# A change to a kernel

A Trainium2 kernel in raw Bass. Each change is traced through the code before it is run; then its result is given, and at the end why.

## The inputs

From the reference program:

~~~python
D_MODEL = 1024
BATCH = 1
SEQ = 512
DEPTH = 1
DEC_BATCH = 8
DEC_SEQ = 4
PAST_LEN = 1024
PAGE_SIZE = 128
EPS = 1e-6
NEG_INF = -1e30
FORCE_SCORE = 1e4
GDN_HEADS = 4
GDN_DK = 128
GDN_DV = 128
GDN_CONV = 4
GDN_CHUNK = 64
NSA_HEADS = 8
NSA_KV_HEADS = 2
NSA_HD = 64
NSA_GROUP = NSA_HEADS // NSA_KV_HEADS
CMP_BLOCK = 32
SEL_BLOCK = 64
SEL_TOPK = 16
WINDOW = 512
SEL_QBLOCK = 64
WIN_QBLOCK = 128
N_KV_STREAMS = 4
REL_BUCKETS = 32
REL_MAX_DIST = 2048
PEER_HEADS = 8
PEER_NKEYS = 128
PEER_EXPERTS = PEER_NKEYS * PEER_NKEYS
PEER_QDIM = 128
PEER_TOPK = 16
PEER_TBLOCK = 256
GDN_QK = GDN_HEADS * GDN_DK
GDN_V = GDN_HEADS * GDN_DV
GDN_CONV_CH = 2 * GDN_QK + GDN_V
NSA_Q = NSA_HEADS * NSA_HD
NSA_KV = NSA_KV_HEADS * NSA_HD
MIX_WIDTH = GDN_V + NSA_Q
OFF_CONV = 0
OFF_Z = OFF_CONV + GDN_CONV_CH
OFF_B = OFF_Z + GDN_V
OFF_A = OFF_B + GDN_HEADS
OFF_NQ = OFF_A + GDN_HEADS
OFF_NKV = OFF_NQ + NSA_Q
OFF_NWIN = OFF_NKV + N_KV_STREAMS * NSA_KV
~~~

The reference program's inputs, by name, type and shape:

~~~text
x_prompt: float32 [1, 512, 1024]
x_sample: float32 [8, 4, 1024]
cache_nsa_kv: float32 [1, 80, 128, 4, 2, 64]
page_table: int32 [8, 8]
state_win_kv: float32 [1, 8, 512, 2, 2, 64]
state_conv: float32 [1, 8, 3, 1536]
state_gdn: float32 [1, 8, 4, 128, 128]
norm1: float32 [1, 1024]
w_in: float32 [1, 1024, 3360]
gdn_conv_w: float32 [1, 4, 1536]
gdn_a_log: float32 [1, 4]
gdn_dt_bias: float32 [1, 4]
gdn_norm: float32 [1, 128]
nsa_q_norm: float32 [1, 64]
nsa_k_norm: float32 [1, 3, 64]
rel_bias: float32 [32, 8]
w_o: float32 [1, 1024, 1024]
norm2: float32 [1, 1024]
peer_wq: float32 [1, 1024, 1024]
peer_subkeys: float32 [1, 8, 2, 128, 64]
peer_u: float32 [1, 16384, 1024]
peer_v: float32 [1, 16384, 1024]
~~~

## The kernel

This version passes the check below. Parts that the changes do not touch are left out, as marked.

~~~python
from contextlib import ExitStack
import math
import numpy as np
import concourse.bass as bass
from concourse import mybir
F32 = mybir.dt.float32
BF16 = mybir.dt.bfloat16
U32 = mybir.dt.uint32
I32 = mybir.dt.int32
ALU = mybir.AluOpType
ACT = mybir.ActivationFunctionType
AX = mybir.AxisListType
P = 128
D_MODEL = 1024
KD = D_MODEL // P
SEQ = 512
DEC_BATCH = 8
DEC_SEQ = 4
NSAMP = DEC_BATCH * DEC_SEQ
TOK = SEQ + NSAMP
TILES = SEQ // P + 1
ROWS = [P] * (TILES - 1) + [NSAMP]
EPS = 1e-6
NEG = -1e30
GH = 4
CONV_CH = 1536
CT = CONV_CH // P
TAPS = 4
# ... lines 29 to 32 left out
CS = TAPS - 1 + DEC_SEQ
# ... lines 34 to 36 left out
        self.eng, self.sem, self.n = eng, sem, 0
# ... lines 38 to 43 left out
class scope:
    def __init__(self, nc, ctx, tag, side="left", light=False):
        self.nc, self.ctx, self.tag, self.sems, self.side, self.light = nc, ctx, tag, [], side, light
        ctx.callback(self.close)
    def sb(self, name, shape, dtype=F32):
        return self.ctx.enter_context(self.nc.sbuf_tensor(f"{self.tag}_{name}", shape, dtype, side=self.side))
    def ps(self, name, shape, dtype=F32):
        return self.ctx.enter_context(self.nc.psum_tensor(f"{self.tag}_{name}", shape, dtype))
    def sem(self, name):
        self.sems.append(self.nc.alloc_semaphore(f"{self.tag}_{name}"))
        return self.sems[-1]
    def close(self):
        if self.sems:
            self.nc.clear_and_free_semaphores(self.sems)
            self.nc.all_engine_barrier(sem_only=self.light)
def project_stage(nc, I, O, S):
    with ExitStack() as ctx:
# ... lines 61 to 67 stand in the diff
        sq = a.sb("sq", [P, TILES])
        ms = a.sb("ms", [P, TILES])
        rt = a.sb("rt", [P, TILES])
        rstd = a.sb("rstd", [P, TILES])
        tp = [a.ps(f"tp{i}", [P, 4, P]) for i in range(2)]
        acc = [a.ps(f"acc{i}", [P, 512]) for i in range(4)]
        accs = [a.ps(f"accs{i}", [P, 512]) for i in range(2)]
        HALF = TOK // 2
# ... lines 76 to 127 left out
        def _(dve):
            def normalise(m):
# ... lines 130 to 134 left out
                dve.reciprocal(rstd[0:r, m:m + 1], rt[0:r, m:m + 1]).then_inc(rstd_ok, 1)
                dve.wait_ge(rstd_ok, m + 1)
                if m == 0:
                    dve.wait_ge(gain_in, 16)
                dve.scalar_tensor_tensor(out=xs[0:r, m % 2, :], in0=x[0:r, m % 2, :],
                                         scalar=rstd[0:r, m:m + 1], in1=gain[0:r, :],
                                         op0=ALU.mult, op1=ALU.mult).then_inc(xs_ok, 1)
# ... lines 142 to 148 stand in the diff
                if kind == "t" and c == 0 and m + 1 < TILES:
                    normalise(m + 1)
                if kind == "t" and j % 2 == 1:
                    dve.wait_ge(mm_ok, j + 1)
                    n = min(512, COLS - c)
                    dve.tensor_copy(S.h_tok[0:ROWS[m], m, c:c + n],
                                    acc[j % 4][0:ROWS[m], 0:n]).then_inc(out_v, 1)
# ... lines 156 to 165 left out
        def _(pe):
# ... lines 167 to 179 left out
            for j, (kind, m, c) in enumerate(jobs):
# ... lines 181 to 184 left out
                if kind == "t":
                    n = min(512, COLS - c)
                    pe.wait_ge(tp_used, 2 * m + 2)
# ... lines 188 to 194 stand in the diff
                    n = c // 4
                    if c % 4 == 0:
                        pe.wait_ge(wc_in[n % 2], 16 * (n // 2 + 1))
                    if c >= 2:
# ... lines 199 to 207 stand in the diff
SAMPLE_LEVELS = int(math.log2(DEC_SEQ))
# ... lines 209 to 307 left out
        tailc_ok, tail_T, tailr_ok, stored = (a.sem(n) for n in ("tailc_ok", "tail_T", "tailr_ok", "stored"))
# ... lines 309 to 394 left out
def delta_stage(nc, I, O, S):
    NP = TILES - 1
    SM = TILES - 1
    QS = P ** -0.5
    with ExitStack() as ctx:
# ... lines 400 to 408 left out
        gl = a.sb("gl", [P, NP, GH])
# ... lines 410 to 416 stand in the diff
        bc = lambda x, r, n: x.unsqueeze(2).to_broadcast([r, GH, n])
        hb = lambda x, r, n: x.unsqueeze(1).to_broadcast([r, GH, n])
# ... lines 419 to 421 left out
        flat, at = S.conv_in[:, :, :].rearrange("p c w -> p (c w)"), DEC_BATCH * GH * P
# ... lines 423 to 425 left out
        small_in, s0_in, stored = a.sem("small_in"), a.sem("s0_in"), a.sem("stored")
        dv_chain, pl_chain, ac_chain = a.sem("dv_chain"), a.sem("pl_chain"), a.sem("ac_chain")
        (nrm_e, root_ok, gates_in, exp_ok, g_ok, gc_mm, gc_ok, egc_ok, fac_ok) = (a.sem(n) for n in (
            "nrm_e", "root_ok", "gates_in", "exp_ok", "g_ok", "gc_mm", "gc_ok", "egc_ok", "fac_ok"))
# ... lines 430 to 434 left out
        (kd_ok, ks_mm, r_ok, vn_mm, vn_sb, ds_mm, st_ok, o1_ok, o_ok, yq_ok, ss_ok) = (a.sem(n) for n in (
            "kd_ok", "ks_mm", "r_ok", "vn_mm", "vn_sb", "ds_mm", "st_ok", "o1_ok", "o_ok", "yq_ok", "ss_ok"))
        (x_ok, kdx_ok, sds_mm, sst_ok, rst_ok, zg_ok, og_ok, ogT_mm, og_out) = (a.sem(n) for n in (
            "x_ok", "kdx_ok", "sds_mm", "sst_ok", "rst_ok", "zg_ok", "og_ok", "ogT_mm", "og_out"))
        items = [(lv, m) for lv in range(1, LEVELS) for m in (range(TILES) if lv < SAMPLE_LEVELS else range(NP))]
        before = [max([i for i in range(q) if items[i][1] == items[q][1]], default=None) if q else None
                  for q in range(len(items))]
# ... lines 442 to 573 left out
        def _(act):
# ... lines 575 to 604 left out
            for n, m in enumerate(scan):
# ... lines 606 to 609 left out
                act.activation(Y[0:r, n % 2, :, :], pb[2][0:r, :, :], ACT.Copy).then_inc(vn_sb, 1)
                act.wait_ge(o_ok, n + 1)
# ... lines 612 to 617 left out
            act.activation(v["rst"][:, :, :], v["ss"][:, :, :], ACT.Sqrt).then_inc(rst_ok, 1)
# ... lines 619 to 625 stand in the diff
            pool.memset(kx[:, :, :, :], 0.0).then_inc(x_ok, 1)
# ... lines 627 to 812 left out
NH = 8
HD = 64
# ... lines 815 to 825 left out
SEQS = 2
# ... lines 827 to 835 left out
    rows = np.concatenate([np.asarray(rel), np.full((1, NH), NEG, np.float32)]).astype(np.float32)
    at = buckets()
# ... lines 838 to 841 left out
    bias_p = laid(h, d, d >= 0).reshape(P, NH * SEQ)
# ... lines 843 to 845 left out
    bias_s = laid(h, d, d >= 0)
    c = np.arange(WIN)[None, :]
    d = WIN + t - c
    return dict(bias_p=bias_p, bias_s=bias_s, bias_w=laid(h, d, d <= WIN))
def keys_stage(nc, I, O, S, scratch):
    NG = 18
    W = NG * HD
    with ExitStack() as ctx:
        a = scope(nc, ctx, "ky")
        gq, gk = a.sb("gq", [P, HD]), a.sb("gk", [P, 3, HD])
        gain = a.sb("gain", [P, NG, HD])
# ... lines 857 to 862 left out
# ... lines 863 to 869 stand in the diff
# ... lines 870 to 873 left out
# ... lines 874 to 882 stand in the diff
            for t in range(DEC_SEQ):
                sp.dma_start(scratch["gates"][t], S.gates[t:NSAMP:DEC_SEQ, TILES - 1, :]).then_inc(gate_out, 16)
            sp.wait_ge(gate_out, 16 * DEC_SEQ)
            for t in range(DEC_SEQ):
# ... lines 887 to 893 stand in the diff
                sp.dma_start(O["kv_rows_prompt"][0, 0, rows].rearrange("t s g d -> t (s g d)"),
                             S.h_tok[:, m, C_KV:C_WIN]).then_inc(stored, 16)
                sp.dma_start(O["win_prompt"][0, 0, rows].rearrange("t s g d -> t (s g d)"),
                             S.h_tok[:, m, C_WIN:C_G]).then_inc(stored, 16)
            sp.wait_ge(hn_ok, TILES)
            sp.dma_start(O["kv_rows_sample"][0].rearrange("b t s g d -> (b t) (s g d)"),
                         S.h_tok[0:NSAMP, TILES - 1, C_KV:C_WIN]).then_inc(stored, 16)
# ... lines 901 to 908 stand in the diff
            dve.wait_ge(gains_in, 32)
            step(dve.memset(gain[:, :, :], 1.0))
# ... lines 911 to 916 left out
            dve.wait_ge(gex_ok, 2)
# ... lines 918 to 1028 left out
def attend_prompt_stage(nc, I, O, S, ex, m, n0, n1):
    nk, nb, nt = (m + 1) * P, 4 * (m + 1), m + 1
    at = lambda i: n0 + int((n1 - n0) * i / (NH + 2))
    with ExitStack() as ctx:
        a = scope(nc, ctx, f"a{m}", light=True)
        lg = a.sb("lg", [P, 2, 2, nk])
# ... lines 1035 to 1041 stand in the diff
        p_s = [a.ps(f"p_s{i}", [P, SEQ]) for i in range(2)]
        p_t = [a.ps(f"p_t{i}", [P, 4, P]) for i in range(2)]
# ... lines 1044 to 1046 left out
        c_mm, c_lg, c_e, c_ok, ct_mm, ct_ok, cpv_mm, c_out, o_ok, oT_mm = (a.sem(n) for n in (
# ... lines 1048 to 1055 left out
        def _(sp):
            if m == 0:
                sp.dma_start(table[:, :], I["page_table"].rearrange("b n -> (b n)").unsqueeze(0)
# ... lines 1059 to 1065 stand in the diff
        def _(pool):
# ... lines 1067 to 1071 left out
        def _(pe):
            def scores(h):
                g, j = h // PH, h % PH
                rows = slice(g * HD, (g + 1) * HD)
# ... lines 1076 to 1125 left out
        def _(dve):
            step = Chain(dve, chain)
            if m == 0:
                dve.wait_ge(table_in, 16)
                dve.wait_ge(row_ok, 1)
# ... lines 1131 to 1136 stand in the diff
            l = lc[:, :, 0:nb]
# ... lines 1138 to 1141 left out
            dve.tensor_tensor(l, l, mc[:, :].unsqueeze(2).to_broadcast([P, NH, nb]), ALU.subtract).then_inc(c_lg, 1)
# ... lines 1143 to 1151 left out
            def copy_turned(h):
# ... lines 1153 to 1156 left out
                dve.tensor_copy(pt[:, h % 2, 1, :, :], p_t[1][:, 0:nt, :]).then_inc(t_ok, 1)
# ... lines 1158 to 1161 left out
            step(dve.tensor_scalar(cf[:, 2, :], sm[:, 2, :], 1e-30, None, ALU.max))
# ... lines 1163 to 1169 stand in the diff
                    logits(i)
# ... lines 1171 to 1174 left out
            dve.wait_ge(pv_mm, NH)
            dve.wait_ge(e_ok, 2 * NH)
# ... lines 1177 to 1179 left out
            for br in range(2):
                last = dve.tensor_tensor(oc[:, br, :, :], p_o[br][:, :, :],
                                         cf[:, br, :].unsqueeze(2).to_broadcast([P, NH, HD]), ALU.mult)
# ... lines 1183 to 1189 stand in the diff
            l = lc[:, :, 0:nb]
# ... lines 1191 to 1193 left out
            act.activation(pct[:, :], p_t[0][:, 1, :], ACT.Copy).then_inc(ct_ok, 1)
            def exps(h):
                act.wait_ge(nm_ok, h + 1)
                for br in range(2):
                    act.activation(lg[:, h % 2, br, :], lg[:, h % 2, br, :], ACT.Exp,
                                   bias=nm[:, h, br:br + 1], accum_out=sm[:, br, h:h + 1]).then_inc(e_ok, 1)
            def copy_turned(h):
# ... lines 1201 to 1205 left out
                act.activation(pt[:, h % 2, 0, :, :], p_t[0][:, 0:nt, :], ACT.Copy).then_inc(t_ok, 1)
            for i in range(NH + 2):
# ... lines 1208 to 1210 left out
                if 1 <= i <= NH:
# ... lines 1212 to 1218 stand in the diff
    NQB, GROUPS_OF = SEQS, DEC_BATCH // SEQS
    R = 32 * NQB
# ... lines 1221 to 1224 left out
    at = lambda bb, i: n0 + int((n1 - n0) * (bb + i) / GROUPS_OF)
    with ExitStack() as ctx:
# ... lines 1227 to 1243 left out
        p_t = [a.ps(f"p_t{i}", [P, 4, P]) for i in range(2)]
# ... lines 1245 to 1249 left out
        s_mm, c_mm, c_lg, c_e, pn_ok, imp_mm, nm_ok, e_ok, pv_mm, o_ok = (a.sem(n) for n in (
            "s_mm", "c_mm", "c_lg", "c_e", "pn_ok", "imp_mm", "nm_ok", "e_ok", "pv_mm", "o_ok"))
# ... lines 1252 to 1276 left out
        def _(pe):
# ... lines 1278 to 1300 left out
            for bb in range(GROUPS_OF):
# ... lines 1302 to 1333 left out
                for b in range(NQB):
                    rows = slice(32 * b, 32 * b + 32)
# ... lines 1336 to 1346 left out
                pe.wait_ge(o_ok, bb + 1)
                pe.transpose(p_t[0][:, 0, 0:R], o2[:, :], S.ident[0:R, 0:R]).then_inc(a_mm, 1)
                ex.pe(pe, at(bb, 1))
# ... lines 1350 to 1355 stand in the diff
                                       S.other_seq[0:R, 0:NQB].unsqueeze(2).to_broadcast([R, NQB, DEC_SEQ]),
                                       S.bias_s[0:R, PAST:PAST + DEC_SEQ].unsqueeze(1)
# ... lines 1358 to 1423 left out
        def _(act):
            for bb in range(GROUPS_OF):
                ex.act(act, at(bb, 0.3))
                act.wait_ge(c_lg, bb + 1)
                act.activation(lc[:, :], lc[:, :], ACT.Exp, bias=nm[:, 0:1], accum_out=sm[:, 0:1]).then_inc(c_e, 1)
                ex.act(act, at(bb, 0.45))
                act.wait_ge(nm_ok, bb + 1)
                act.activation(ls[:, :], ls[:, :], ACT.Exp, bias=nm[:, 1:2], accum_out=sm[:, 1:2]).then_inc(e_ok, 1)
                act.activation(lw[:, :], lw[:, :], ACT.Exp, bias=nm[:, 2:3], accum_out=sm[:, 2:3]).then_inc(e_ok, 1)
                ua = A_USES * bb
                act.wait_ge(a_mm, ua + 1)
                act.activation(pts[:, 0:4, :], p_t[0][:, :, 0:R], ACT.Copy).then_inc(a_ok, 1)
                act.wait_ge(a_mm, ua + 2)
# ... lines 1437 to 1447 stand in the diff
            act.wait_ge(a_ok, A_USES * GROUPS_OF)
            act.sem_inc(ex.mixed, 1)
PEERS = 8
KEYS = 128
TOPK = 16
PICKS = PEERS * TOPK
FAR = -3e38
# ... lines 1455 to 1463 stand in the diff
        self.I, self.O, self.S = I, O, S
        a = scope(nc, ctx, "ex", side="right", light=True)
        self.uv = a.sb("uv", [P, SLOTS, 2 * D_MODEL])
        self.xn = a.sb("xn", [P, 2, D_MODEL])
        self.hres = a.sb("hres", [P, 2, D_MODEL])
# ... lines 1469 to 1472 left out
        self.dots, self.ge = (a.sb(n, [P, 2, BATCH]) for n in ("dots", "ge"))
# ... lines 1474 to 1480 stand in the diff
        self.dot_ok, self.ge_ok, self.w_ok, self.diag_ok, self.v_used, self.y_ok = (a.sem(n) for n in (
            "dot_ok", "ge_ok", "w_ok", "diag_ok", "v_used", "y_ok"))
# ... lines 1483 to 1490 stand in the diff
        m = min(n // P, TILES - 1)
# ... lines 1492 to 1500 left out
    def last(self, m):
# ... lines 1502 to 1569 left out
    def act(self, act, upto):
        for n in range(self.n_act, upto):
            b = n // BATCH
            if n < UNITS and n % BATCH == BATCH - 1:
                act.wait_ge(self.dot_ok, BATCH * (b + 1))
                if b >= 2:
                    act.wait_ge(self.w_ok, b - 1)
                act.activation(self.ge[:, b % 2, :], self.dots[:, b % 2, :], ACT.Gelu).then_inc(self.ge_ok, 1)
            j = n - D_LAG
            if 0 <= j < UNITS and not self.on_dve(j):
                m, k = self.tile(j)
                i = sum(not self.on_dve(i) for i in range(j))
                act.wait_ge(self.w_ok, j // BATCH + 1)
                if i == 0:
                    act.wait_ge(self.spread_ok, 1)
                if i >= D_SLOTS:
                    act.wait_ge(self.v_used, i - D_SLOTS + 1)
                r = ROWS[m]
                shape = self.S.ident[:, :] if m < TILES - 1 else self.spread[:, :]
                act.activation(self.diag[:, i % D_SLOTS, 0:r], shape, ACT.Copy,
                               scale=self.w[:, j // BATCH % 4, j % BATCH:j % BATCH + 1]).then_inc(self.diag_ok, 1)
        self.n_act = max(upto, self.n_act)
    def pe(self, pe, upto):
        for n in range(self.n_pe, upto):
            j = n - C_LAG
            if 0 <= j < UNITS and not self.on_dve(j):
                m, k = self.tile(j)
                ours = [i for i in range(self.last(m) - self.size(m), self.last(m)) if not self.on_dve(i)]
                r, s = ROWS[m], j % SLOTS
                i = sum(not self.on_dve(i) for i in range(j))
                pe.wait_ge(self.diag_ok, i + 1)
                pe.wait_ge(self.uv_in[s], 16 * (j // SLOTS + 1))
                if j == ours[0] and m >= 1:
                    pe.wait_ge(self.y_ok, m)
                for half in range(2):
                    c = D_MODEL + half * 512
                    mm = pe.matmul(self.out[0:r, half, :], self.diag[:, i % D_SLOTS, 0:r],
                                   self.uv[:, s, c:c + 512], start=(j == ours[0]), stop=(j == ours[-1]))
                mm.then_inc(self.v_used, 1)
        self.n_pe = max(upto, self.n_pe)
    def weights(self, sp, upto):
        for c in range(self.n_ring, min(upto, CHUNKS * TILES)):
            k, s = c % CHUNKS, c % W_SLOTS
            w = self.I["w_o"][0] if k < KD else self.I["peer_wq"][0]
            if c >= W_SLOTS:
                sp.wait_ge(self.ring_used, c - W_SLOTS + 1)
            sp.dma_start(self.ring[:, s, :], w[k % KD * P:(k % KD + 1) * P, :]).then_inc(self.ring_in[s], 16)
# ... lines 1617 to 1620 left out
    def store(self, sp, m):
        dst = self.O["y_prompt"][0, m * P:(m + 1) * P, :] if m < TILES - 1 else \
            self.O["y_sample"].rearrange("b t d -> (b t) d")
        sp.wait_ge(self.y_ok, m + 1)
# ... lines 1625 to 1638 stand in the diff
        n0 = n1
    return out
SHARE = shares()
def route_stage(nc, I, O, S, ex, m, n0, n1):
# ... lines 1643 to 1656 stand in the diff
        val = a.sb("val", [P, 2 * heads, TOPK])
        where = a.sb("where", [P, 2 * heads, TOPK], U32)
        wf = a.sb("wf", [P, 2, heads, TOPK])
        top = a.sb("top", [P, heads, TOPK])
        pos = a.sb("pos", [P, heads, TOPK], U32)
# ... lines 1662 to 1674 stand in the diff
        psc = [[b[c][:, :].rearrange("p (h n) -> p h n", n=KEYS) for c in range(2)] for b in (acc, pq)]
        scs = big[:, :].rearrange("p (h c n) -> p h c n", c=2, n=KEYS)
        mm_ok, h_ok, sq_ok, ms_ok, root_ok, xn_ok, tp_mm, xnT_ok = (a.sem(n) for n in (
            "mm_ok", "h_ok", "sq_ok", "ms_ok", "root_ok", "xn_ok", "tp_mm", "xnT_ok"))
        q_mm, qa_ok, qv_ok, qT_mm, qT_ok, sc_mm, sc_ok, top_ok, exp_ok = (a.sem(n) for n in (
            "q_mm", "qa_ok", "qv_ok", "qT_mm", "qT_ok", "sc_mm", "sc_ok", "top_ok", "exp_ok"))
        chain = a.sem("chain")
# ... lines 1682 to 1687 stand in the diff
            if m >= 1:
                ex.load_x(sp, m)
            ex.weights(sp, CHUNKS * (m + 1) + W_SLOTS)
            if sample:
                sp.wait_ge(sc_ok, 4)
                for i in range(QUADRANTS):
                    rows = slice(i * NSAMP, (i + 1) * NSAMP)
                    sp.dma_start(sc[rows, :, :].rearrange("p i n -> p (i n)"), big[0:r, 512 * i:512 * i + 512])\
                        .then_inc(sc_in, 16)
                for i in range(1, QUADRANTS):
                    rows = slice(i * NSAMP, (i + 1) * NSAMP)
                    sp.dma_start(ex.xn[rows, par, :], xn).then_inc(ex.spread_in, 16)
                sp.wait_ge(sc_in, 16 * QUADRANTS)
# ... lines 1701 to 1707 stand in the diff
                    for part in range(2):
# ... lines 1709 to 1730 stand in the diff
# ... lines 1731 to 1733 left out
            if m == 0:
                pe.wait_ge(ex.keys_in, 16)
            pe.wait_ge(qT_ok, 2)
            pe.wait_ge(h_ok, 1)
            for n in range(2):
                for j in range(4):
                    for c in range(2):
                        rows = slice(c * HD, (c + 1) * HD)
# ... lines 1742 to 1746 left out
        def _(dve):
            step = Chain(dve, chain)
# ... lines 1749 to 1755 stand in the diff
                c = slice(part * 512, part * 512 + 512)
                last = dve.tensor_tensor(hres[:, c], acc[part][0:r, :], hres[:, c], ALU.add)
            last.then_inc(h_ok, 1)
            dve.wait_ge(sq_ok, 1)
# ... lines 1760 to 1778 stand in the diff
                    for i in range(n):
                        last = dve.max(vals(i)[:, lo:lo + 8], src(i))
# ... lines 1781 to 1783 left out
                    for i in range(n):
                        last = dve.max_index(places(i)[:, lo:lo + 8], vals(i)[:, lo:lo + 8], src(i))
                    step(last)
                    if lo == 0:
                        ex.dve(dve, at3(1))
                        for i in range(n):
                            last = dve.match_replace(src(i), vals(i)[:, 0:8], src(i), FAR)
                        step(last)
                ex.dve(dve, at3(2))
            def picks(g, since, until):
                part = lambda f: at(since + (until - since) * f)
                gate = ex.gate[:, par, heads * TOPK * g:heads * TOPK * (g + 1)].rearrange("p (h k) -> p h k", h=heads)
                pick = ex.pick[:, par, heads * TOPK * g:heads * TOPK * (g + 1)].rearrange("p (h k) -> p h k", h=heads)
# ... lines 1797 to 1802 stand in the diff
                step(dve.tensor_tensor(cand[:, :, :, :], v[:, :, 0, :].unsqueeze(3).to_broadcast(shape),
                                       v[:, :, 1, :].unsqueeze(2).to_broadcast(shape), ALU.add))
                best(lambda h: top[:, h, :], heads, lambda h: cand[:, h, :, :].rearrange("p a b -> p (a b)"),
                     lambda h: pos[:, h, :], lambda i: part(0.4 + 0.1 * (i + 1)))
                if m >= 2 and g == 0:
                    ex.wait_used(dve, ex.last(m - 2) - 1)
                    ex.wait_used(dve, ex.last(m - 2) - 2)
                    ex.wait_used(dve, ex.last(m - 2) - 3)
                step(dve.tensor_tensor(gate, top[:, :, :], top[:, :, 0:1].to_broadcast([P, heads, TOPK]), ALU.subtract))
                dve.sem_inc(top_ok, 1)
                step(dve.tensor_scalar(half[:, 0, :, :], pos[:, :, :], 4, None, ALU.logical_shift_right))
                step(dve.tensor_scalar(half[:, 1, :, :], pos[:, :, :], TOPK - 1, None, ALU.bitwise_and))
                step(dve.tensor_copy(halff[:, :, :, :], half[:, :, :, :]))
                for c in range(2):
                    step(dve.tensor_tensor(cand[:], halff[:, c, :, :].unsqueeze(3).to_broadcast(shape),
                                           S.index16[:, :].unsqueeze(1).unsqueeze(1).to_broadcast(shape), ALU.is_equal))
                    step(dve.tensor_tensor(cand[:], cand[:], wf[:, c, :, :].unsqueeze(2).to_broadcast(shape), ALU.mult))
                    step(dve.tensor_reduce(eid[:, c, :, :], cand[:], AX.X, ALU.add))
                    ex.dve(dve, part(0.8 + 0.1 * c))
                dve.wait_ge(exp_ok, g + 1)
                step(dve.tensor_reduce(tot[:, :], gate, AX.X, ALU.add))
                step(dve.reciprocal(tot[:, :], tot[:, :]))
                step(dve.tensor_tensor(gate, gate, tot[:, :].unsqueeze(2).to_broadcast([P, heads, TOPK]), ALU.mult))
# ... lines 1826 to 1849 stand in the diff
            act.wait_ge(qT_mm, 1)
            act.activation(qT[:, 0:4, 0:r], tp[0][:, :, 0:r], ACT.Copy).then_inc(qT_ok, 1)
            act.wait_ge(qT_mm, 2)
            for n in range(2):
                act.wait_ge(sc_mm, n + 1)
# ... lines 1855 to 1861 stand in the diff
            ex.act(act, n1)
# ... lines 1863 to 1865 left out
def experts_end(nc, ex):
    with ExitStack() as ctx:
# ... lines 1868 to 1870 left out
        def _(sp):
            for m in range(TILES - 2, TILES):
# ... lines 1873 to 1878 stand in the diff
# ... lines 1879 to 1889 left out
    S.ident = a.sb("ident", [P, P])
    S.index16 = a.sb("index16", [P, TOPK])
    S.mean = a.sb("mean", [P, 2 * CB - 4])
    S.other_seq = a.sb("other_seq", [P, 4])
    S.peers = a.sb("peers", [P, P])
    S.in_group = a.sb("in_group", [P, 2])
def shared(nc, ctx, S):
    a = scope(nc, ctx, "sh")
    S.ones, S.upper, S.neg_strict, S.neg_upper = (
        a.sb(n, [P, P]) for n in "ones upper neg_strict neg_upper".split())
    S.join = a.sb("join", [P, LEVELS, P])
    S.seq_ones, S.seq_upper, S.seq_neg_strict, S.seq_neg_upper = (
        a.sb(n, [NSAMP, NSAMP]) for n in "seq_ones seq_upper seq_neg_strict seq_neg_upper".split())
    S.seq_pick = a.sb("seq_pick", [NSAMP, DEC_BATCH])
    S.mean_rep = a.sb("mean_rep", [P, TILES - 1, P])
# ... lines 1905 to 1910 stand in the diff
    S.x_in, S.gain_in = [a.sem(f"x_in{i}") for i in range(2)], a.sem("gain_in")
    S.w_tok = a.sb("w_tok", [P, KD, COLS])
    S.w_in = [a.sem(f"w_in{k}") for k in range(KD)]
def shared_delta(nc, ctx, S):
    a = scope(nc, ctx, "sg")
    S.cs = a.sb("cs", [P, CT, TOK])
    S.zs = a.sb("zs", [P, TILES, 512])
    S.nrm = a.sb("nrm", [P, TILES, 8])
def shared_attend(nc, ctx, S):
    a = scope(nc, ctx, "sa", side="right", light=True)
    region = a.sb("region", [P, NH * SEQ + PH * TOK + 2 * SEQ + (TILES - 1) * 2 * P + NH * HD])
    at = NH * SEQ
    S.bias = region[:, 0:at].rearrange("p (h k) -> p h k", h=NH)
    S.qT = region[:, at:at + PH * TOK].rearrange("p (j t) -> p j t", j=PH)
    at += PH * TOK
    S.kT = region[:, at:at + 2 * SEQ].rearrange("p (b t) -> p b t", b=2)
    at += 2 * SEQ
    S.v = region[:, at:at + (TILES - 1) * 2 * P].rearrange("p (m b d) -> p m b d", m=TILES - 1, b=2)
# ... lines 1929 to 1934 stand in the diff
    S.gates = a.sb("gates", [P, TILES, 24])
    S.gates_s = a.sb("gates_s", [SEQS * 32, DEC_BATCH // SEQS, 3])
    S.bias_s = a.sb("bias_s", [P, PAST + DEC_SEQ])
    S.bias_w = a.sb("bias_w", [P, WIN])
    S.page_row = a.sb("page_row", [P, DEC_BATCH * PAGES], U32)
# ... lines 1940 to 1946 stand in the diff
                 y_prompt, y_sample, kv_rows_prompt, win_prompt, conv_prompt, gdn_prompt,
                 kv_rows_sample, win_sample, conv_sample, gdn_sample):
    I = dict(x_prompt=x_prompt, x_sample=x_sample, cache_rows=cache_rows, win_rows=win_rows, page_table=page_table,
             state_win_kv=state_win_kv, state_conv=state_conv, state_gdn=state_gdn, norm1=norm1, w_in=w_in,
             gdn_conv_w=gdn_conv_w, gdn_a_log=gdn_a_log, gdn_dt_bias=gdn_dt_bias, gdn_norm=gdn_norm,
             nsa_q_norm=nsa_q_norm, nsa_k_norm=nsa_k_norm, bias_p=bias_p, bias_s=bias_s, bias_w=bias_w, w_o=w_o, norm2=norm2,
             peer_wq=peer_wq, peer_keysT=peer_keysT, peer_uv=peer_uv)
# ... lines 1954 to 1956 left out
    S = Shared()
# ... lines 1958 to 1973 left out
        ex = Experts(nc, whole, I, O, S)
        n0 = 0
        for stage, m, n1 in PLAN:
# ... lines 1977 to 2002 left out
    rows = _np.array(inputs['cache_nsa_kv'][0]).reshape(-1, P, 4 * P)
# ... lines 2004 to 2018 left out
~~~

## The check

Each version is built for the chip and then run in the instruction-level simulator with its race detector on. The run must end, and the outputs must be finite and agree with the reference within bounds. A version can fail by a data race, a semaphore race, a deadlock, NaN or inf, wrong values, a read of memory that it has not written, or a refusal by the build. The simulator fills memory that was never written with NaN and refuses most reads of bytes that still belong to an earlier tile.

## Change 1, to the kernel above

~~~diff
--- before.py
+++ after.py
@@ -61,7 +61,7 @@
         a = scope(nc, ctx, "pj")
         x, gain, x_in, gain_in = S.x, S.gain, S.x_in, S.gain_in
         junk = a.sb("junk", [P, D_MODEL], BF16)
-        xnT = S.mixT
+        xnT = lambda k: (S.mixG, S.mixX)[k // GH][:, k % GH, :]
         w_tok, w_in = S.w_tok, S.w_in
         w_conv = a.sb("w_conv", [P, 2, KD, 512])
         xs = a.sb("xs", [P, 2, D_MODEL])
@@ -142,7 +142,7 @@
                 for g in range(2):
                     n = 2 * m + g
                     dve.wait_ge(tp_ok, n + 1)
-                    dve.tensor_copy(xnT[:, 4 * g:4 * g + 4, m * P:m * P + r],
+                    dve.tensor_copy((S.mixG, S.mixX)[g][:, :, m * P:m * P + r],
                                     tp[n % 2][:, :, 0:r]).then_inc(tp_used, 1)
             normalise(0)
             for j, (kind, m, c) in enumerate(jobs):
@@ -188,7 +188,7 @@
                     for k in range(KD):
                         if j == 0:
                             pe.wait_ge(w_in[k], 16)
-                        mm = pe.matmul(acc[j % 4][0:ROWS[m], 0:n], xnT[:, k, m * P:m * P + ROWS[m]],
+                        mm = pe.matmul(acc[j % 4][0:ROWS[m], 0:n], xnT(k)[:, m * P:m * P + ROWS[m]],
                                        w_tok[:, k, c:c + n], start=(k == 0), stop=(k == KD - 1))
                     mm.then_inc(mm_ok, 1)
                 else:
@@ -199,9 +199,9 @@
                         pe.wait_ge(samp_out, c - 1)
                     for k in range(KD):
                         w = w_conv[:, n % 2, k, c % 4 * P:(c % 4 + 1) * P]
-                        pe.matmul(accs[j % 2][:, 0:HALF], w, xnT[:, k, HALF:TOK],
+                        pe.matmul(accs[j % 2][:, 0:HALF], w, xnT(k)[:, HALF:TOK],
                                   start=(k == 0), stop=(k == KD - 1))
-                        mm = pe.matmul(acc[j % 4][:, 0:HALF], w, xnT[:, k, 0:HALF],
+                        mm = pe.matmul(acc[j % 4][:, 0:HALF], w, xnT(k)[:, 0:HALF],
                                        start=(k == 0), stop=(k == KD - 1))
                     mm.then_inc(mm_ok, 1)
 LEVELS = int(math.log2(P))
@@ -410,7 +410,7 @@
         kn, knT, vb, aT, L, U, T = (a.sb(n, [P, TILES, GH, P]) for n in "kn knT vb aT L U T".split())
         LM = a.sb("LM", [P, 2, GH, P])
         Y = S.h_tok[:, 0:2, C_Z:C_Z + GH * P].rearrange("p x (h n) -> p x h n", h=GH)
-        spare = S.mixT[:, GH:KD, :].rearrange("p c t -> p (c t)")
+        spare = S.mixX[:, :, :].rearrange("p c t -> p (c t)")
         dm, dt_ = (spare[:, i * 1024:(i + 1) * 1024].rearrange("p (x h n) -> p x h n", x=2, h=GH) for i in range(2))
         pb = [a.ps(f"pb{i}", [P, 4, P]) for i in range(8)]
         block = ctx.enter_context(nc.Block())
@@ -619,7 +619,7 @@
             for m in range(TILES):
                 r = ROWS[m]
                 act.wait_ge(ogT_mm, m + 1)
-                act.activation(S.mixT[:, 0:GH, m * P:m * P + r], pb[m % 2][:, :, 0:r], ACT.Copy).then_inc(og_out, 1)
+                act.activation(S.mixG[:, :, m * P:m * P + r], pb[m % 2][:, :, 0:r], ACT.Copy).then_inc(og_out, 1)
         @block.gpsimd
         def _(pool):
             pool.memset(st[:, :, :], 0.0).then_inc(x_ok, 1)
@@ -863,7 +863,7 @@
         pv = a.ps("pv", [P, P])
         gains_in, gain_ok, sq_ok, ss_ok, rs_ok, root_ok, hg_ok, hn_ok = (a.sem(n) for n in (
             "gains_in", "gain_ok", "sq_ok", "ss_ok", "rs_ok", "root_ok", "hg_ok", "hn_ok"))
-        bias_in, stored, gex_ok = (a.sem(n) for n in ("bias_in", "stored", "gex_ok"))
+        gex_ok, stored = a.sem("gex_ok"), S.rows_out
         qT_mm, kT_mm, qT_ok, kT_ok, cmp_mm, qbd_ok, gz_ok, gate_ok, gate_out = (a.sem(n) for n in (
             "qT_mm", "kT_mm", "qT_ok", "kT_ok", "cmp_mm", "qbd_ok", "gz_ok", "gate_ok", "gate_out"))
         chain, ac_chain = a.sem("chain"), a.sem("ac_chain")
@@ -874,9 +874,9 @@
         def _(sp):
             sp.dma_start(gq[:, :], I["nsa_q_norm"].to_broadcast([P, HD])).then_inc(gains_in, 16)
             sp.dma_start(gk[:, :, :], I["nsa_k_norm"].to_broadcast([P, 3, HD])).then_inc(gains_in, 16)
-            sp.dma_start(S.bias[:, :, :].rearrange("p h k -> p (h k)"), I["bias_p"]).then_inc(bias_in, 16)
-            sp.dma_start(S.bias_s[:, :], I["bias_s"]).then_inc(bias_in, 16)
-            sp.dma_start(S.bias_w[:, :], I["bias_w"]).then_inc(bias_in, 16)
+            sp.dma_start(S.bias[:, :, :].rearrange("p h k -> p (h k)"), I["bias_p"]).then_inc(S.bias_in, 16)
+            sp.dma_start(S.bias_s[:, :], I["bias_s"]).then_inc(S.bias_in, 16)
+            sp.dma_start(S.bias_w[:, :], I["bias_w"]).then_inc(S.bias_in, 16)
             sp.dma_start(O["win_sample"][0, :, 0:WIN - DEC_SEQ], I["state_win_kv"][0, :, DEC_SEQ:WIN])\
                 .then_inc(stored, 16)
             sp.wait_ge(gate_ok, 1)
@@ -887,7 +887,7 @@
                 for bb in range(DEC_BATCH // SEQS):
                     sp.dma_start(S.gates_s[t:32 * SEQS:DEC_SEQ, bb, :],
                                  dram(scratch["gates"], (t * DEC_BATCH + SEQS * bb) * 24, [[3, SEQS * NH], [1, 3]]))\
-                        .then_inc(bias_in, 16)
+                        .then_inc(S.gates_in, 16)
             for m in range(TILES - 1):
                 sp.wait_ge(hn_ok, m + 1)
                 rows = slice(m * P, (m + 1) * P)
@@ -901,8 +901,6 @@
             for b in range(DEC_BATCH):
                 sp.dma_start(O["win_sample"][0, b, WIN - DEC_SEQ:WIN].rearrange("t s g d -> t (s g d)"),
                              S.h_tok[b * DEC_SEQ:(b + 1) * DEC_SEQ, TILES - 1, C_WIN:C_G]).then_inc(stored, 16)
-            sp.wait_ge(stored, 16 * (2 * TILES + DEC_BATCH))
-            sp.wait_ge(bias_in, 16 * (3 + DEC_BATCH // SEQS * DEC_SEQ))
         @block.vector
         def _(dve):
             step = Chain(dve, chain)
@@ -1035,7 +1033,9 @@
         pt = a.sb("pt", [P, 2, 2, nt, P])
         lc = a.sb("lc", [P, NH, NB])
         pct = a.sb("pct", [P, P])
-        oc = a.sb("oc", [P, 3, NH, HD])
+        oc = lg[:, :, :, :].rearrange("p x b k -> p (x b k)")[:, 0:2 * NH * HD].rearrange(
+            "p (b h d) -> p b h d", b=2, h=NH) if m >= 1 else a.sb("oc", [P, 2, NH, HD])[:, :, :, :]
+        occ = a.sb("occ", [P, NH, HD])
         mx, nm = a.sb("mx", [P, NH, 2]), a.sb("nm", [P, NH, 2])
         sm, cf = a.sb("sm", [P, 3, NH]), a.sb("cf", [P, 3, NH])
         mc = a.sb("mc", [P, NH])
@@ -1059,7 +1059,6 @@
                              .to_broadcast([P, DEC_BATCH * PAGES])).then_inc(table_in, 16)
                 ex.load_x(sp, 0)
                 ex.weights(sp, W_SLOTS)
-                sp.dma_start(ex.gain[:, :], I["norm2"].to_broadcast([P, D_MODEL])).then_inc(ex.gain_in, 16)
                 sp.dma_start(ex.keys[:, :, :].rearrange("p h n -> p (h n)"), I["peer_keysT"]).then_inc(ex.keys_in, 16)
                 sp.wait_ge(table_in, 16)
         @block.gpsimd
@@ -1131,6 +1130,8 @@
                 step(dve.tensor_copy(rowf[:, :], row[:, :]))
                 step(dve.tensor_scalar(S.page_row[:, :], table[:, :], float(P), rowf[:, 0:1], ALU.mult, ALU.add))
             step(dve.memset(lc[:, :, :], 0.0))
+            if m == 0:
+                dve.wait_ge(S.bias_in, 16 * 3)
             dve.wait_ge(c_mm, 1)
             sc = p_t[0][:, 0, :].rearrange("p (h n) -> p h n", h=NH)[:, :, 0:nb]
             y0 = SEQ - P - m * P + 31
@@ -1163,7 +1164,7 @@
             step(dve.reciprocal(cf[:, 2, :], cf[:, 2, :]))
             step(dve.tensor_tensor(cf[:, 2, :], cf[:, 2, :], gt[:, 0, :], ALU.mult))
             dve.wait_ge(cpv_mm, 1)
-            dve.tensor_tensor(oc[:, 2, :, :], p_t[1][:, :, :].rearrange("p a b -> p (a b)").rearrange(
+            dve.tensor_tensor(occ[:, :, :], p_t[1][:, :, :].rearrange("p a b -> p (a b)").rearrange(
                 "p (h d) -> p h d", h=NH), cf[:, 2, :].unsqueeze(2).to_broadcast([P, NH, HD]), ALU.mult).then_inc(c_out, 1)
             for i in range(NH + 2):
                 if 1 <= i < NH:
@@ -1183,7 +1184,7 @@
             step(last)
             dve.wait_ge(c_out, 1)
             step(dve.tensor_tensor(oc[:, 0, :, :], oc[:, 0, :, :], oc[:, 1, :, :], ALU.add))
-            dve.tensor_tensor(oc[:, 0, :, :], oc[:, 0, :, :], oc[:, 2, :, :], ALU.add).then_inc(o_ok, 1)
+            dve.tensor_tensor(oc[:, 0, :, :], oc[:, 0, :, :], occ[:, :, :], ALU.add).then_inc(o_ok, 1)
             ex.dve(dve, n1)
         @block.scalar
         def _(act):
@@ -1212,7 +1213,7 @@
                     copy_turned(i - 1)
                 ex.act(act, at(i + 0.8))
             act.wait_ge(oT_mm, 1)
-            act.activation(S.mixT[:, GH:KD, m * P:(m + 1) * P], p_t[0][:, :, :], ACT.Copy).then_inc(ex.mixed, 1)
+            act.activation(S.mixA[:, :, :], p_t[0][:, :, :], ACT.Copy).then_inc(ex.mixed, 1)
             ex.act(act, n1)
 def attend_sample_stage(nc, I, O, S, ex, n0, n1):
     NEW = NSAMP
@@ -1350,6 +1351,7 @@
         @block.vector
         def _(dve):
             step = Chain(dve, chain)
+            dve.wait_ge(S.gates_in, 16 * (DEC_BATCH // SEQS) * DEC_SEQ)
             step(dve.memset(nb[:, :, :, :], NEG))
             for bb in range(GROUPS_OF):
                 step(dve.tensor_tensor(nb[:, bb, NQB * bb:NQB * bb + NQB, :],
@@ -1437,11 +1439,11 @@
                 act.activation(ptw[:, :, :], p_t[0][:, :, 0:R], ACT.Copy).then_inc(a_ok, 1)
                 ex.act(act, at(bb, 0.65))
                 act.wait_ge(a_mm, ua + 3)
-                c0 = SEQ + NQB * DEC_SEQ * bb
+                c0 = NQB * DEC_SEQ * bb
                 for par in range(2):
                     rows = slice(par * HD, (par + 1) * HD)
                     src = p_t[0][rows, 0, 0:R].rearrange("p (b j q t) -> p q j b t", b=NQB, j=4, q=2, t=DEC_SEQ)
-                    last = act.activation(S.mixT[rows, GH:KD, c0:c0 + NQB * DEC_SEQ].rearrange(
+                    last = act.activation(S.mixA[rows, :, c0:c0 + NQB * DEC_SEQ].rearrange(
                         "p j (b t) -> p j b t", t=DEC_SEQ), src[:, par], ACT.Copy)
                 last.then_inc(a_ok, 1)
                 ex.act(act, at(bb, 1))
@@ -1455,9 +1457,9 @@
 BATCH = 2
 UNITS = SEQ + NSAMP
 QUADRANTS = P // NSAMP
-SLOTS, D_SLOTS = 9, 4
-W_LAG, D_LAG, C_LAG = 1, BATCH, BATCH + 1
-A_LAG, Y_LAG, AHEAD = C_LAG, C_LAG + 3, SLOTS - C_LAG - 1
+SLOTS, D_SLOTS = 11, 5
+W_LAG, D_LAG, C_LAG = 1, BATCH, BATCH + 2
+A_LAG, Y_LAG, AHEAD = C_LAG, C_LAG + 2, SLOTS - C_LAG - 1
 CHUNKS, W_SLOTS = 2 * KD, 4
 class Experts:
     def __init__(self, nc, ctx, I, O, S):
@@ -1474,7 +1476,6 @@
         self.w = a.sb("w", [P, 4, BATCH])
         self.keys = a.sb("keys", [P, PEERS, KEYS])
         self.ring = a.sb("ring", [P, W_SLOTS, D_MODEL])
-        self.gain = a.sb("gain", [P, D_MODEL])
         self.out = a.ps("out", [P, 2, 512])
         self.uv_in = [a.sem(f"uv_in{i}") for i in range(SLOTS)]
         self.ready, self.spread_in, self.spread_ok = (a.sem(n) for n in ("ready", "spread_in", "spread_ok"))
@@ -1483,8 +1484,8 @@
         self.v_added = a.sem("v_added")
         self.y_out = [a.sem(f"y_out{i}") for i in range(2)]
         self.ring_in = [a.sem(f"ring_in{i}") for i in range(W_SLOTS)]
-        self.ring_used, self.keys_in, self.gain_in, self.mixed = (a.sem(n) for n in (
-            "ring_used", "keys_in", "gain_in", "mixed"))
+        self.ring_used, self.keys_in, self.mixed = (a.sem(n) for n in (
+            "ring_used", "keys_in", "mixed"))
         self.x_in = [a.sem(f"x_in{i}") for i in range(2)]
         self.n_dve = self.n_act = self.n_pe = self.n_uv = self.n_ring = 0
     def tile(self, n):
@@ -1625,14 +1626,14 @@
         sp.dma_start(dst, self.hres[0:ROWS[m], m % 2, :]).then_inc(self.y_out[m % 2], 16)
     def stored(self, sp, m):
         sp.wait_ge(self.y_out[m % 2], 16 * (m // 2 + 1))
-PLAN = [("attend", 0, 0), ("route", 0, 24), ("attend", 1, 54), ("route", 1, 114), ("attend", 2, 160), ("route", 2, 220),
-        ("attend", 3, 280), ("route", 3, 340), ("sample", 4, 470), ("route", 4, 500)]
+PLAN = [("attend", 0, 0), ("route", 0, 20), ("attend", 1, 50), ("route", 1, 118), ("attend", 2, 164), ("route", 2, 232),
+        ("attend", 3, 290), ("route", 3, 358), ("sample", 4, 468), ("route", 4, 502)]
 def shares():
     out, n0 = [], 0
     for stage, m, n1 in PLAN + [("end", TILES, UNITS + Y_LAG)]:
         for n in range(n0, n1):
             takes, of = {"attend": (1, 2), "sample": (1, 2), "end": (1, 3)}.get(
-                stage, (2, 3) if n < n0 + 0.3 * (n1 - n0) else (0, 1))
+                stage, (2, 3) if n < n0 + 0.36 * (n1 - n0) else (0, 1))
             j = n - C_LAG
             if 0 <= j < UNITS:
                 out.append(j < SEQ and j % of < takes)
@@ -1643,14 +1644,14 @@
     r, par = ROWS[m], m % 2
     sample = m == TILES - 1
     if m == 0:
-        at = lambda share: n0 + int(max(share - 0.65, 0) / 0.35 * (n1 - n0))
+        at = lambda share: n0 + int(max(share - 0.7, 0) / 0.3 * (n1 - n0))
     else:
         at = lambda share: n0 + int(share * (n1 - n0))
     heads = 2 if sample else 4
     with ExitStack() as ctx:
         a = scope(nc, ctx, f"r{m}", light=True)
         xnT = a.sb("xnT", [P, KD, P])
-        qT = a.sb("qT", [P, PEERS, P])
+        qT = xnT
         big = a.sb("big", [P, 2 * PEERS * KEYS])
         sc = big[:, :].rearrange("p (i n) -> p i n", n=KEYS)
         q = big[0:r, 0:D_MODEL]
@@ -1662,13 +1663,16 @@
         half = a.sb("half", [P, 2, heads, TOPK], U32)
         halff = a.sb("halff", [P, 2, heads, TOPK])
         eid = a.sb("eid", [P, 2, heads, TOPK])
-        cand = a.sb("cand", [P, heads, TOPK, TOPK])
+        cand = xnT[:, 0:2 * heads, :].rearrange("p (h x) n -> p h (x n)", h=heads).rearrange(
+            "p h (a b) -> p h a b", a=TOPK)
         sq, ms, rt, rstd, tot = (a.sb(n, [P, k]) for n, k in (
             ("sq", 1), ("ms", 1), ("rt", 1), ("rstd", 1), ("tot", heads)))
         if sample:
             sc = a.sb("sc", [P, 2 * heads, KEYS])
             sc_in = a.sem("sc_in")
         hres, xn = ex.hres[0:r, par, :], ex.xn[0:r, par, :]
+        gain, row_one = big[0:1, D_MODEL:2 * D_MODEL], a.sb("row_one", [1, P])
+        gain_in, one_ok, gain_mm = a.sem("gain_in"), a.sem("one_ok"), a.sem("gain_mm")
         acc = [a.ps(f"acc{i}", [P, 512]) for i in range(2)]
         tp = [a.ps(f"tp{i}", [P, 4, P]) for i in range(2)]
         pq = [a.ps(f"pq{i}", [P, 512]) for i in range(2)]
@@ -1682,6 +1686,7 @@
         block = ctx.enter_context(nc.Block(no_gpsimd_drain=True))
         @block.sync
         def _(sp):
+            sp.dma_start(gain, I["norm2"]).then_inc(gain_in, 16)
             if m >= 2:
                 ex.store(sp, m - 2)
                 ex.stored(sp, m - 2)
@@ -1701,7 +1706,7 @@
                 sp.wait_ge(ex.spread_in, 16 * (QUADRANTS - 1))
         @block.tensor
         def _(pe):
-            def project(out, lhsT, first):
+            def project(out, lhsT, first, since, until):
                 for k in range(KD):
                     c = CHUNKS * m + first + k
                     pe.wait_ge(ex.ring_in[c % W_SLOTS], 16 * (c // W_SLOTS + 1))
@@ -1709,22 +1714,29 @@
                         mm = pe.matmul(out[part][0:r, :], lhsT(k), ex.ring[:, c % W_SLOTS, part * 512:part * 512 + 512],
                                        start=(k == 0), stop=(k == KD - 1))
                     mm.then_inc(ex.ring_used, 1)
+                    ex.pe(pe, at(since + (until - since) * (k + 1) / KD))
             pe.wait_ge(ex.mixed, m + 1)
-            project(acc, lambda k: S.mixT[:, k, m * P:m * P + r], 0)
+            project(acc, lambda k: S.mixG[:, k, m * P:m * P + r] if k < GH else S.mixA[:, k - GH, 0:r], 0, 0, 0.15)
             pe.wait_ge(ex.ring_used, CHUNKS * m + KD)
             pe.sem_inc(mm_ok, 1)
-            ex.pe(pe, at(0.05))
+            pe.wait_ge(gain_in, 16)
+            pe.wait_ge(one_ok, 1)
+            for part in range(2):
+                mm = pe.matmul(pq[part][0:r, :], row_one[:, 0:r], gain[:, part * 512:part * 512 + 512],
+                               start=True, stop=True)
+            mm.then_inc(gain_mm, 1)
+            ex.pe(pe, at(0.18))
             pe.wait_ge(xn_ok, 1)
             for g in range(2):
                 for k in range(4):
                     mm = pe.transpose(tp[g][:, k, 0:r], xn[:, (4 * g + k) * P:(4 * g + k + 1) * P], S.ident[0:r, 0:r])
                 mm.then_inc(tp_mm, 1)
-            ex.pe(pe, at(0.13))
+            ex.pe(pe, at(0.2))
             pe.wait_ge(xnT_ok, 2)
-            project(pq, lambda k: xnT[:, k, 0:r], KD)
+            project(pq, lambda k: xnT[:, k, 0:r], KD, 0.2, 0.35)
             pe.wait_ge(ex.ring_used, CHUNKS * (m + 1))
             pe.sem_inc(q_mm, 1)
-            ex.pe(pe, at(0.22))
+            ex.pe(pe, at(0.35))
             pe.wait_ge(qa_ok, 1)
             pe.wait_ge(qv_ok, 1)
             for g in range(2):
@@ -1749,7 +1761,8 @@
             if m == 0:
                 dve.tensor_reduce(ex.spread[:, :], S.ident[:, :].rearrange("p (q t) -> p t q", t=NSAMP), AX.X, ALU.add)\
                     .then_inc(ex.spread_ok, 1)
-            ex.dve(dve, at(0.05))
+            dve.memset(row_one[:, :], 1.0).then_inc(one_ok, 1)
+            ex.dve(dve, at(0.15))
             dve.wait_ge(mm_ok, 1)
             dve.wait_ge(ex.x_in[par], 16 * (m // 2 + 1))
             for part in range(2):
@@ -1760,19 +1773,21 @@
             dve.tensor_scalar(ms[0:r, :], sq[0:r, :], 1.0 / D_MODEL, EPS, ALU.mult, ALU.add).then_inc(ms_ok, 1)
             dve.wait_ge(root_ok, 1)
             step(dve.reciprocal(rstd[0:r, :], rt[0:r, :]))
-            if m == 0:
-                dve.wait_ge(ex.gain_in, 16)
-            dve.scalar_tensor_tensor(out=xn, in0=hres, scalar=rstd[0:r, 0:1], in1=ex.gain[0:r, :],
-                                     op0=ALU.mult, op1=ALU.mult).then_inc(xn_ok, 1)
-            ex.dve(dve, at(0.13))
+            dve.wait_ge(gain_mm, 1)
+            for part in range(2):
+                c = slice(part * 512, part * 512 + 512)
+                last = dve.scalar_tensor_tensor(out=xn[:, c], in0=hres[:, c], scalar=rstd[0:r, 0:1],
+                                                in1=pq[part][0:r, :], op0=ALU.mult, op1=ALU.mult)
+            last.then_inc(xn_ok, 1)
+            ex.dve(dve, at(0.18))
             dve.wait_ge(tp_mm, 2)
             dve.tensor_copy(xnT[:, 4:8, 0:r], tp[1][:, :, 0:r]).then_inc(xnT_ok, 1)
-            ex.dve(dve, at(0.22))
+            ex.dve(dve, at(0.35))
             dve.wait_ge(q_mm, 1)
             dve.tensor_copy(q[:, 512:1024], pq[1][0:r, :]).then_inc(qv_ok, 1)
             dve.wait_ge(qT_mm, 2)
             dve.tensor_copy(qT[:, 4:8, 0:r], tp[1][:, :, 0:r]).then_inc(qT_ok, 1)
-            ex.dve(dve, at(0.3))
+            ex.dve(dve, at(0.4))
             shape = [P, heads, TOPK, TOPK]
             def best(vals, n, src, places, at3):
                 for lo in (0, 8):
@@ -1797,6 +1812,7 @@
                 best(lambda i: val[:, i, :], 2 * heads, lambda i: sc[:, 2 * heads * g + i, :], lambda i: where[:, i, :],
                      lambda i: part(0.13 * (i + 1)))
                 f = where[:, :, :].rearrange("p (h c) k -> p h c k", c=2)
+                dve.wait_ge(sc_ok, 4)
                 dve.tensor_scalar(wf[:, 0, :, :], f[:, :, 0, :], float(KEYS), None, ALU.mult)
                 dve.tensor_copy(wf[:, 1, :, :], f[:, :, 1, :])
                 v = val[:, :, :].rearrange("p (h c) k -> p h c k", c=2)
@@ -1826,24 +1842,24 @@
                 dve.tensor_tensor(pick, eid[:, 0, :, :], eid[:, 1, :, :], ALU.add).then_inc(ex.ready, 1)
             if sample:
                 dve.wait_ge(sc_in, 16 * QUADRANTS)
-                picks(0, 0.3, 1)
+                picks(0, 0.4, 1)
             else:
                 dve.wait_ge(sc_ok, 2)
-                picks(0, 0.3, 0.65)
+                picks(0, 0.4, 0.7)
                 dve.wait_ge(sc_ok, 4)
-                picks(1, 0.65, 1)
+                picks(1, 0.7, 1)
             ex.dve(dve, n1)
         @block.scalar
         def _(act):
-            ex.act(act, at(0.05))
+            ex.act(act, at(0.15))
             act.wait_ge(h_ok, 1)
             act.activation(big[0:r, 0:D_MODEL], hres, ACT.Square, accum_out=sq[0:r, :]).then_inc(sq_ok, 1)
             act.wait_ge(ms_ok, 1)
             act.activation(rt[0:r, :], ms[0:r, :], ACT.Sqrt).then_inc(root_ok, 1)
-            ex.act(act, at(0.13))
+            ex.act(act, at(0.18))
             act.wait_ge(tp_mm, 1)
             act.activation(xnT[:, 0:4, 0:r], tp[0][:, :, 0:r], ACT.Copy).then_inc(xnT_ok, 1)
-            ex.act(act, at(0.22))
+            ex.act(act, at(0.35))
             act.wait_ge(q_mm, 1)
             act.wait_ge(sq_ok, 1)
             act.activation(q[:, 0:512], pq[0][0:r, :], ACT.Copy).then_inc(qa_ok, 1)
@@ -1855,7 +1871,7 @@
                 for c in range(2):
                     act.activation(scs[0:r, 4 * n:4 * n + 4, c, :], psc[n][c][0:r, :, :], ACT.Copy).then_inc(sc_ok, 1)
             for g in range(1 if sample else 2):
-                ex.act(act, at(0.82 if sample else (0.56, 0.92)[g]))
+                ex.act(act, at(0.85 if sample else (0.62, 0.92)[g]))
                 act.wait_ge(top_ok, g + 1)
                 gate = ex.gate[:, par, heads * TOPK * g:heads * TOPK * (g + 1)]
                 act.activation(gate, gate, ACT.Exp).then_inc(exp_ok, 1)
@@ -1873,6 +1889,7 @@
                 ex.store(sp, m)
             for m in range(TILES - 2, TILES):
                 ex.stored(sp, m)
+            sp.wait_ge(ex.S.rows_out, 16 * (2 * TILES + DEC_BATCH))
         @block.gpsimd
         def _(pool):
             ex.pool(pool, end)
@@ -1905,6 +1922,7 @@
     S.head_rows = a.sb("head_rows", [P, 8])
     S.h_tok = a.sb("h_tok", [P, TILES, COLS])
     S.conv_in = a.sb("conv_in", [P, CT, CW])
+    S.mixX = a.sb("mixX", [P, KD - GH, TOK])
 def shared_weights(nc, ctx, S):
     a = scope(nc, ctx, "sw")
     S.x, S.gain = a.sb("x", [P, 2, D_MODEL]), a.sb("gain", [P, D_MODEL])
@@ -1929,6 +1947,7 @@
     at += (TILES - 1) * 2 * P
     S.vbd = region[:, at:at + NH * HD].rearrange("p (h d) -> p h d", h=NH)
     S.region = region
+    S.bias_in, S.gates_in, S.rows_out = a.sem("bias_in"), a.sem("gates_in"), a.sem("rows_out")
     S.kT_new, S.v_new = a.sb("kT_new", [P, 2, NSAMP]), a.sb("v_new", [NSAMP, 2, P])
     S.kcT = a.sb("kcT", [P, GROUPS, NB])
     S.qbd = a.sb("qbd", [P, DEC_BATCH, GROUPS, PH, DEC_SEQ])
@@ -1940,7 +1959,8 @@
 def scratch_tensors(nc):
     return {"gates": nc.dram_tensor("scratch_gates", [DEC_SEQ, DEC_BATCH, 24], F32, kind="Internal").ap()}
 def mix(nc, ctx, S):
-    S.mixT = scope(nc, ctx, "mx").sb("mixT", [P, KD, TOK])
+    a = scope(nc, ctx, "mx")
+    S.mixG, S.mixA = a.sb("mixG", [P, GH, TOK]), a.sb("mixA", [P, KD - GH, P])
 def decoder_step(nc, x_prompt, x_sample, cache_rows, win_rows, page_table, state_win_kv, state_conv, state_gdn,
                  norm1, w_in, gdn_conv_w, gdn_a_log, gdn_dt_bias, gdn_norm, nsa_q_norm, nsa_k_norm,
                  bias_p, bias_s, bias_w, w_o, norm2, peer_wq, peer_keysT, peer_uv,
~~~

### Trace

1. The diff, hunk by hunk.
- Project: `xnT` becomes a lambda over `S.mixG` (k 0-3) and `S.mixX` (k 4-7); one DVE copy and three matmul operands follow.
- Delta: `spare` over `S.mixX`; the gated output goes to `S.mixG`.
- Keys: `bias_in` is split into `S.bias_in` and `S.gates_in`, `stored` becomes `S.rows_out`, and two closing SP waits are removed.
- Attend prompt: `oc` aliases `lg` for m>=1, new `occ`, a wait on `S.bias_in`, output to `S.mixA`, the `ex.gain` load removed.
- Attend sample: wait on `S.gates_in`; output to `S.mixA` columns 0-31.
- Experts: SLOTS 11, D_SLOTS 5, C_LAG 4, Y_LAG 6, AHEAD 6; `ex.gain` gone; new PLAN and share fractions.
- Route: `qT = xnT`, `cand` a view of `xnT`, the gain row in `big`, spread through `pq` by a matmul; expert work placed inside `project`; new shares and a `sc_ok` wait.
- End: wait on `rows_out`. Allocation: `mixX` next to `h_tok`; `mixG` and `mixA` in `mix`.

2. Project and delta. DVE writes group g=0 to `mixG[:, :, m*P:m*P+r]` and g=1 to `mixX`. Matmul k=3 reads `mixG` row 3, k=4 reads `mixX` row 0, and k=7 reads row 3. `tp_used >= 2*m+2` guards both groups as before. `spare` needs 2*1024 floats and `mixX` has 4*544 = 2176. The names are consistent and every byte read has a writer.

3. Keys, bias and gates. Three DMAs raise `S.bias_in` to 48; the DVE of attend 0 has `dve.wait_ge(S.bias_in, 16 * 3)` before its logits. The gates loop has 4*4 = 16 DMAs, so 256, which is exactly what the sample stage waits for. Both waits ask for the full sum of their semaphore, so no partial completion can meet them.

4. Keys, row stores. The DMAs on `stored` (now `S.rows_out`) number 1 + 2*4 + 1 + 8 = 18, giving 288; `16 * (2 * TILES + DEC_BATCH)` is also 288. Seventeen of them read `S.h_tok`, for example `S.h_tok[:, m, C_KV:C_WIN]`. The removed `sp.wait_ge(stored, ...)` was the one printed wait for those reads inside the stage. The new wait stands only in `experts_end`. The question is whether the `h_tok` bytes are rewritten in between.

5. Is `h_tok` still allocated during the attend and route stages? COLS is 512+8+512+512+256+24 = 1824, so `h_tok` takes 5*1824*4 = 36480 bytes per partition. Its scope also holds `conv_in`, 12 rows of at least 512 columns (over 24 KB), and `mixX` (8704 bytes), so over 69 KB. The experts need `uv` 11*8192 = 90112, `xn` and `hres` 16384, `ring` 16384 and `keys` 4096, so 126976. The attend region is 8832*4 = 35328, and `bias_s` with `bias_w` adds 6160. With `mixG` and `mixA` at 10752, these come to about 179 KB. Adding over 69 KB gives about 248 KB, beyond the 224 KiB that the Trainium skill gives for a partition. Since the passing version is near the same total, the scope with `h_tok` must be closed before the experts exist, and its bytes are reused.

6. Who reuses them, and is that ordered? `conv_in` and `mixX` follow `h_tok` in its scope; the experts come from the right, with `ring` among the later names, while stage scopes such as `a0` and `r0` come from the left. With roughly 179 KB persistent, about 30 KB remains at most for stages, smaller than `h_tok` alone, so the experts' block must cover part of the old 81 KB-class scope, and the left stages (`big` 8192, `xnT` 4096) start where that scope started. Writes begin immediately: attend 0 issues `ex.load_x(sp, 0)` and `ex.weights(sp, W_SLOTS)`, and the engines write `lg`, `pt` and later `big`.

7. Could something else order the stores before those writes? The end of a stage clears `self.sems`, to which `S.rows_out` no longer belongs, and calls `all_engine_barrier`; that orders engines. That the data of these stores, issued from SP, has moved is shown by their full semaphore count, not by this barrier: the Trainium skill's DMA page says that transfers through one engine are not ordered and that the author's ordering is the completion semaphore. The SP queue being the issuer of both the stores and `ex.weights` is therefore, by that page, no substitute for that count. `hn_ok` orders the producers before the stores, the wrong direction. No printed wait on `rows_out` precedes the reuse. The stores' reads of `h_tok` and the later writes are unordered. The exact addresses and lines 1958 to 1973 are left out, so the overlapping pair cannot be named.

8. Attend. For m=1 `lg` has 4*256 = 1024 floats, just the 2*512 of `oc`; it is written after `pv_mm >= 8` and `e_ok >= 16`, behind the exponents and the PE's reads that feed PV. `occ` is written by the compressed branch before `c_out` and added after `dve.wait_ge(c_out, 1)`. `mixA` is read by route m before its own `ring_used` wait, and rewritten only after a stage barrier; those are engine accesses that PE has itself waited for.

9. Route aliases. `qT` is written after `qT_mm`, which PE reaches past `q_mm`, so all reads of `xnT` are over. `cand` with 4 heads is 8*128 = 4*256, with 2 heads 4*128 = 2*256; it is first written after `dve.wait_ge(sc_ok, 4)`, and the fourth count follows the last score matmul's copy. ACT reaches that count without needing the DVE's `top_ok`, so the wait can be met.

10. Gain row. The DMA writes `big[0:1, 1024:2048]`; the Square and `q` use columns 0-1023. PE waits `gain_in` 16 and `one_ok` 1, and the K=1 matmul fills one bank per part. The DVE multiply has one PSUM tensor input, which is legal. PE overwrites `pq` only after `xnT_ok >= 2`, behind `xn_ok`. The scores overwrite the gain columns after `gain_mm`.

11. Expert pacing. Unit n+6 takes the slot of n-5, released at step n-1 with C_LAG 4. Route 1 ends at 118, so gathers reach about 124, below 128; the others reach 238, 364 and 508 against 256, 384 and 512. For g=0 the DVE gives `top_ok` after share 0.61, ACT stops at 0.62, and the DVE runs to 0.67 before `exp_ok`; for g=1 0.91, 0.92, 0.97. No cycle appears.

12. Weighing. Aliases, counts and pacing close. Space is tight but cannot be summed. The finding is the lost wait: output DMAs still reading `h_tok` while freed bytes are written by later stages. It does not depend on values and holds for every schedule the detector considers, so the forecast is a data race between a row store and the first writer of its bytes.

Verdict before the run: it fails with a data race (chance of passing: 21 in 100).

### Result

The version failed with a data race.

~~~text
RaceCondition: Single-core race (core 0)
WRITE(ex_keys) without proper synchronization with prior op READ(sh_h_tok) that updates sa_rows_out to 160, but this WRITE only waited on sa_rows_out >= 0 since its last clear or decrement (49 increments before that are not counted). Both are SDMA packets (numbered per (queue, engine) ring, over the whole run, in the order their producers registered them): prior is packets on HWDGE queue of SP (qSPDynamicHW) engines 0,1,2,3,4,5,6,7,8,9,10,11,12,13,14,15 (#61 on engine 0); current is packets on HWDGE queue of SP (qSPDynamicHW) engines 0,1,2,3,4,5,6,7,8,9,10,11,12,13,14,15 (#76 on engine 0): the [cut]
Prior Instruction I-2944 :  SP DMACopy wait:S[ky_hn_ok]>=5 out=[dt.float32@out_6_dram_set:[[512, 32], [1, 512]]] in=[dt.float32@sh_h_tok_set+8328:[[9120, 32], [1, 512]]] queue=qSPDynamicHW mode=Copy oob_is_err=True cce_op=AluOpType.bypass single_packet=False ant_dge_precooked=True  update:S[sa_rows_out]+=16
Current Instruction I-3177 :  SP DMACopy out=[dt.float32@ex_keys_set:[[1024, 128], [1, 1024]]] in=[dt.float32@in_peer_keysT_dram_set:[[1024, 128], [1, 1024]]] queue=qSPDynamicHW mode=Copy oob_is_err=True cce_op=AluOpType.bypass single_packet=False ant_dge_precooked=True  update:S[ex_keys_in]+=16
~~~

## Trying a fix

Steps 4 to 7 found it. The prior, I-2944, is the tenth `stored` DMA (160), `kv_rows_sample` reading `sh_h_tok`; I-3177 loads `ex_keys`. The message is cut. The removed `stored` wait must precede the keys barrier, covering every engine's reuse; a wait before `ex.keys` covers only SP.

~~~diff
--- before.py
+++ after.py
@@ -902,4 +902,5 @@
                 sp.dma_start(O["win_sample"][0, b, WIN - DEC_SEQ:WIN].rearrange("t s g d -> t (s g d)"),
                              S.h_tok[b * DEC_SEQ:(b + 1) * DEC_SEQ, TILES - 1, C_WIN:C_G]).then_inc(stored, 16)
+            sp.wait_ge(stored, 16 * (2 * TILES + DEC_BATCH))
         @block.vector
         def _(dve):
~~~

The eighteen stores give 288, exactly what the wait asks, so all reads of `h_tok` end before the keys scope closes and its barrier passes. The later wait in `experts_end` asks for the same 288 and stays satisfiable. Space is unchanged, and bias and gates stay deferred. The risk is a second fault hidden so far: the route aliases, the gain row or the new expert pacing. The printed counts close there, which outweighs the left-out lines. Chance of passing: 79 in 100.

The patched version passed the check.

The pass confirms that the restored wait closes the reported race. The patched version was not run on a chip. The patch cures the fault with more order than needed: the wait for 288 also covers the first store, a copy between DRAM tensors that reads no `S.h_tok`. The try says that the wait must precede the keys barrier, which is stricter than the rule: waits ahead of every write that reuses the bytes would also do. The patch gives up the deferral of all row stores, while the bias and gate waits stay deferred. The `rows_out` wait in `experts_end` is now redundant and could go.

## Why change 1 failed

The deciding rule is the Trainium skill's DMA page: a DMA's full semaphore count, not a partial one, shows that its data has moved, and nothing orders DMAs across the 16 engines. Before the change, the closing SP wait came ahead of the barrier that ends the stage, so no later writer could meet a store in flight. On a chip the stored rows could be wrong: the store's 32 partitions are spread over 16 engines, while the 128-partition load writes partitions 0 to 31 from engines 0 to 7, so reader and writer sit partly on different engines.

The trace in hindsight. The trace's forecast was right. Steps 4 to 7 decided it: the count of 288, the missing wait, the forced reuse and the lack of DMA order.

Step 7 repeats the page's rule that transfers through one engine are not ordered, but it leaves out a guarantee of the same page. When a later descriptor completes on one engine's queue, an earlier one has finished reading, though not writing. For a read followed by a write, as here, it is the order across engines that is absent.

Step 5's reuse rested partly on "near the same total", for which it gave no sum, and step 6's placement on left-out allocation lines. The message settles that `ex_keys` overlays `sh_h_tok`; step 7 named `ex.weights` and step 6 also `ex.load_x`, but not the load that was reported. The patched version keeps what steps 8 to 11 closed, and its run raised nothing against them.

To carry over. When a wait on output stores is moved past the end of the scope that owns their source, check which later DMA or engine first writes those freed bytes. For stores issued from SP, as here, a barrier between engines does not replace their full semaphore count. A shared issuing queue alone does not replace it; it does where each store's read and the later write of its bytes run in order in one ring of one DMA engine.
